# A change to a kernel

A Trainium2 kernel in Tile. Each change is traced through the code before it is run; then its result is given, and at the end why.

## The inputs

From the reference program:

~~~python
D_MODEL = 1024
BATCH = 1
SEQ = 256
DEPTH = 1
N_HEADS = 8
HEAD_DIM = 128
ATTN_WIDTH = N_HEADS * HEAD_DIM
CONV_WIDTH = 1024
CONV_K = 3
MOBA_BLOCK = 256
MOBA_TOPK = 3
Q_CHUNK = 8
N_BUCKETS = 32
MAX_DISTANCE = 128
EPS = 1e-6
IN_WIDTHS = (ATTN_WIDTH, ATTN_WIDTH, ATTN_WIDTH, ATTN_WIDTH,
             CONV_WIDTH, CONV_WIDTH, CONV_WIDTH, CONV_WIDTH,
             D_MODEL, D_MODEL)
IN_COLS = sum(IN_WIDTHS)
IN_OFFSETS = tuple(int(o) for o in np.cumsum(IN_WIDTHS)[:-1])
kernel_name = "moba_shortconv_gated_hybrid_layer"
_drawn_inputs = setup_inputs
def setup_inputs(seed: int = 0) -> dict:
    key = jax.random.key(seed)
    ks = jax.random.split(key, 13)
    nrm = jax.random.normal
    f32 = jnp.float32
    return {
        "x": nrm(ks[0], (BATCH, SEQ, D_MODEL), f32),
        "c": nrm(ks[1], (BATCH, D_MODEL), f32),
        "norm_g": 1.0 + 0.05 * nrm(ks[2], (DEPTH, D_MODEL), f32),
        "w_ada": 0.5 * D_MODEL ** -0.5 * nrm(ks[3], (DEPTH, D_MODEL, 3 * D_MODEL), f32),
        "b_ada": 0.1 * nrm(ks[4], (DEPTH, 3 * D_MODEL), f32),
        "w_in": D_MODEL ** -0.5 * nrm(ks[5], (DEPTH, D_MODEL, IN_COLS), f32),
        "conv_w": CONV_K ** -0.5 * nrm(ks[6], (DEPTH, CONV_K, CONV_WIDTH), f32),
        "w_o_attn": ATTN_WIDTH ** -0.5 * nrm(ks[7], (DEPTH, ATTN_WIDTH, D_MODEL), f32),
        "w_o_conv": CONV_WIDTH ** -0.5 * nrm(ks[8], (DEPTH, CONV_WIDTH, D_MODEL), f32),
        "w_out": D_MODEL ** -0.5 * nrm(ks[9], (DEPTH, D_MODEL, D_MODEL), f32),
        "rel_bias": 0.5 * nrm(ks[10], (N_BUCKETS, N_HEADS), f32),
        "final_g": 1.0 + 0.05 * nrm(ks[11], (D_MODEL,), f32),
    }
def setup_inputs(seed=0):
    import zlib
    import numpy as np
    out = dict(_drawn_inputs(seed))
    spreads = {}
    factors = {'norm_g': 3.329, 'rel_bias': 4.818}
    for name, (base, spread) in spreads.items():
        noise = np.random.default_rng([zlib.crc32(name.encode()), seed]).standard_normal(out[name].shape)
        drawn = base * np.exp(spread * noise) if base else spread * noise
        out[name] = __import__('jax').numpy.asarray(drawn.astype(out[name].dtype))
    for name, factor in factors.items():
        out[name] = (out[name] * factor).astype(out[name].dtype)
    return out
~~~

## The kernel

This version passes the check below. Parts that the changes do not touch are left out, as marked.

~~~python
import math
from contextlib import ExitStack
import numpy as np
import concourse.bass as bass
import concourse.tile as tile
from concourse import mybir
from concourse.masks import make_identity
from concourse._compat import with_exitstack
F32 = mybir.dt.float32
F32R = mybir.dt.float32r
AF = mybir.ActivationFunctionType
ALU = mybir.AluOpType
PSUM = bass.MemoryType.PSUM
P = 128
D = 1024
S = 256
NH = 8
KT = D // P
NT = 16
EPS = 1e-6
NEG = -1.0e30
BLK = {n: i * D for i, n in enumerate(("q", "k", "v", "ga", "cb", "cc", "cx", "gc", "ma", "mc"))}
WARM = 6
WARM2 = 3
HALF = 8
AHEAD = 3
EARLY = 2
CUTS = (384, 704, D)
UNITS = ([("ada", i) for i in range(KT)] + [("gate", i) for i in range(4)]
         + [("v", n, kh) for n in range(2) for kh in range(2)]
         + [(b, j) for b in ("cc", "cx", "cb", "ga", "gc") for j in range(4)]
         + [(b, n, kh) for b in ("ma", "mc", "oa", "oc", "wo") for n in range(2) for kh in range(2)])
UNIT = {key: i for i, key in enumerate(UNITS)}
@with_exitstack
def layer_kernel(ctx: ExitStack, tc, x, c, vec, wp_all, slab_all, onehot, final_g, out):
    nc = tc.nc
    x, out = x[0], out[0]
    const = ctx.enter_context(tc.tile_pool(name="const", bufs=1))
    big = ctx.enter_context(tc.tile_pool(name="big", bufs=1))
    wp = ctx.enter_context(tc.tile_pool(name="wp", bufs=3))
    tp = ctx.enter_context(tc.tile_pool(name="tp", bufs=2))
    ps = ctx.enter_context(tc.tile_pool(name="ps", bufs=1, space=PSUM))
    RAW_BUFS = 5
    ring, turn = list(range(8)), [0]
    def bank(name, at=None):
        if at is None:
            at = ring[turn[0] % len(ring)]
            turn[0] += 1
        return ps.tile([P, 512], F32, tag=f"b{at}", name=name)
    def raw_tile(shape, name):
        return wp.tile(shape, F32, tag="raw", name=name, bufs=RAW_BUFS)
    def load(key, name):
        t = raw_tile([P, 2048], name)
        nc.sync.dma_start(t, wp_all[UNIT[key]])
        return t
    def split(raw, shape, name, n=1, pin=lambda i: i):
        hi = wp.tile(shape, F32R, tag="hi", name=name + "h")
        lo = wp.tile(shape, F32R, tag="lo", name=name + "l")
        w = shape[1] // n
        for i in range(n):
            s = slice(i * w, (i + 1) * w)
            pin(nc.scalar.activation(hi[:, s], raw[:, s], AF.Copy))
            pin(nc.vector.tensor_sub(lo[:, s], raw[:, s], hi[:, s].bitcast(F32)))
        return hi, lo
    pin = tc.keep_in_program_order
    H = big.tile([P, KT, 512], F32R, tag="H", name="H")
    QK = big.tile([P, 2 * NH, S], F32, tag="QK", name="QK")
    V = big.tile([P, 2, D], F32, tag="V", name="V")
    xx = big.tile([P, 4, D], F32, tag="GA", name="xx")
    xnT = big.tile([P, KT, S], F32, tag="BI", name="xnT")
    wide = big.tile([P, 2 * D], F32, tag="W2", name="wide")
    csb, cs = wide[:, 0:D], wide[:, D:D + P]
    oneh, rv = wide[0:32, D + P:D + 4 * P + NH], wide[0:NH, D + 4 * P + NH:D + 7 * P + NH]
    crows = const.tile([KT, P], F32, name="crows")
    vecs = const.tile([56, P], F32, name="vecs")
    ident = const.tile([P, P], F32, name="ident")
    ones = const.tile([P, P], F32, name="ones")
    mhalf = const.tile([P, 1], F32, name="mhalf")
    vT = const.tile([P, 56], F32, name="vT")
    scs = const.tile([P, KT, 2], F32, name="scs")
    half = const.tile([P, 2], F32, name="half")
    msc = const.tile([P, KT], F32, name="msc")
    gcol = const.tile([P, KT], F32, name="gcol")
    adas, slabs, hfs, his, los = {}, {}, {}, {}, {}
    def load_ada(i, parts=range(2)):
        if i not in adas:
            adas[i] = big.tile([P, 2048], F32, tag=("AT", "YB", "V")[i % 3], name=f"ada{i}")
        unit = wp_all[UNIT["ada", i]]
        for s in parts:
            src = bass.AP(tensor=unit.tensor, offset=unit.offset + s * P * D, ap=[[D, P], [1, D]])
            pin(nc.sync.dma_start(adas[i][:, s * D:(s + 1) * D], src))
    def load_slab(i, h):
        if h == 0:
            slabs[i] = raw_tile([P, NT * P], f"slab{i}")
        cols = slice(HALF * P, NT * P) if h else slice(0, HALF * P)
        pin(nc.sync.dma_start(slabs[i][:, cols], slab_all[(2 * i + h) * P:(2 * i + h + 1) * P, :]))
    def load_ktile(i):
        load_slab(i, 0)
        if i + 1 < KT:
            load_ada(i + 1, range(1 if i == EARLY else 2))
        load_slab(i, 1)
        if i == EARLY:
            load_ada(i + 1, [1])
# ... lines 104 to 121 left out
    warmup = const.tile([P, 1], F32, name="warmup")
    pin(nc.scalar.activation(warmup, mhalf, AF.Sigmoid))
    wt = bank("wt")
    def warm(n):
        for _ in range(n):
            pin(nc.tensor.matmul(wt[:, 0:P], ones, ones, start=True, stop=True))
    def inv_rms(ms, name):
        r = tp.tile([P, 1], F32, tag="rs", name=name)
        pin(nc.gpsimd.tensor_tensor(r, ms, mhalf, op=ALU.pow))
        return r
    def bias(i, s):
        return msc[:, i:i + 1] if s else vT[:, 8 + 2 * i:9 + 2 * i]
    def first_dots(a):
        for s in range(2):
            src = adas[0][:, a * D + s * 512:a * D + (s + 1) * 512]
            pin(nc.vector.tensor_tensor_reduce(src, src, pc[a], vT[:, 0:1] if s else 1.0,
                                               half[:, s:s + 1] if a else bias(0, s), ALU.mult, ALU.add,
                                               scs[:, 0, s:s + 1] if a else half[:, s:s + 1]))
    def wide_dot(i, parts=range(2)):
        for s in parts:
            src = adas[i][:, s * D:(s + 1) * D]
            pin(nc.vector.tensor_tensor_reduce(src, src, csb, vT[:, i:i + 1] if s else 1.0, bias(i, s),
                                               ALU.mult, ALU.add, scs[:, i, s:s + 1]))
    def modulated(i, dst):
        pin(nc.scalar.activation(dst, xnT[:, i, :], AF.Identity, scale=scs[:, i, 1:2], bias=scs[:, i, 0:1]))
    def full_h(i):
        hfs[i] = tp.tile([P, S], F32, tag="low", name=f"hf{i}", bufs=4)
        modulated(i, hfs[i])
    def high_h(i):
        modulated(i, H[:, i, 0:S])
    def low_h(i):
        pin(nc.vector.tensor_sub(H[:, i, S:2 * S], hfs[i], H[:, i, 0:S].bitcast(F32)))
    def span(h):
        return range(h * HALF, (h + 1) * HALF)
    def split_slab(i, h):
        if i not in his:
            his[i] = wp.tile([P, NT * P], F32R, tag="hi", name=f"slab{i}h")
            los[i] = wp.tile([P, NT * P], F32R, tag="lo", name=f"slab{i}l")
        js = span(h)
        cols = slice(js[0] * P, (js[-1] + 1) * P)
        pin(nc.scalar.activation(his[i][:, cols], slabs[i][:, cols], AF.Copy))
    def low_slab(i, h, n=1):
        js = span(h)
        w = len(js) * P // n
        for c0 in range(js[0] * P, (js[-1] + 1) * P, w):
            cols = slice(c0, c0 + w)
            pin(nc.vector.tensor_sub(los[i][:, cols], slabs[i][:, cols], his[i][:, cols].bitcast(F32)))
    def passes(i, acc, order):
        for w, x, js, last in order:
            for j in js:
                pin(nc.tensor.matmul(acc[j // 2][:, (j % 2) * S:(j % 2 + 1) * S], w[i][:, j * P:(j + 1) * P], x,
                                     start=(i == 0 and j // 2 not in opened), stop=(i == KT - 1 and last == 1),
                                     skip_group_check=True))
                opened.add(j // 2)
    def xn_trans(t, k):
        c0 = (k % 2) * S + t * P
        pin(nc.tensor.transpose(px[k // 2][:, c0:c0 + P], xx[:, t, k * P:(k + 1) * P], ident))
    ss = tp.tile([P, 2], F32, name="ss")
# ... lines 180 to 183 left out
    def broadcast(n):
        for k in range(4 * n, 4 * n + 4):
            col = ident[:, k:k + 1]
            row = bass.AP(tensor=col.tensor, offset=col.offset, ap=[col.ap[0], [0, P]])
            pin(nc.tensor.matmul(pc[n][:, (k % 4) * P:(k % 4 + 1) * P], row, cs, start=True, stop=True))
    def csb_part(n):
        pin(nc.vector.tensor_copy(csb[:, n * 512:(n + 1) * 512], pc[n]))
    def xn_pair(g):
        return xnT[:, 2 * g:2 * g + 2, :].rearrange("p a b -> p (a b)")
# ... lines 193 to 205 left out
    r0 = inv_rms(ss[:, 0:1], "r0")
    pin(nc.scalar.activation(flat[:, 2 * D + 1:3 * D + 2], flat[:, D:2 * D + 1], AF.Square, scale=D ** -0.5,
                             accum_out=ss[:, 1:2]))
    r1 = inv_rms(ss[:, 1:2], "r1")
    quarters = [slice(q * S, (q + 1) * S) for q in range(4)]
    for cols in quarters[0:2]:
        pin(nc.scalar.activation(xx[:, 1, cols], xx[:, 1, cols], AF.Copy, scale=r1))
    pin(nc.gpsimd.tensor_scalar_mul(xx[:, 1, quarters[2]], xx[:, 1, quarters[2]], r1))
    first_dots(0)
    pin(nc.vector.tensor_scalar_mul(xx[:, 0, :], xx[:, 0, :], r0))
# ... lines 216 to 219 left out
    def xn_group(g, t):
        for k in range(2 * g, 2 * g + 2):
            xn_trans(t, k)
    for g in range(4):
        xn_group(g, 0)
    warm(WARM2)
    for g in range(4):
        xn_group(g, 1)
    hfs[0] = tp.tile([P, S], F32, tag="low", name="hf0", bufs=4)
    pin(nc.scalar.activation(hfs[0], px[0][:, 0:S], AF.Identity, scale=scs[:, 0, 1:2], bias=scs[:, 0, 0:1]))
    pin(nc.scalar.activation(H[:, 0, 0:S], hfs[0], AF.Copy))
    pin(nc.scalar.activation(xnT[:, 1, :], px[0][:, S:], AF.Copy))
    pin(nc.scalar.activation(rv[:, 127:], pb[:, 127:], AF.Copy))
    low_h(0)
    split_slab(0, 1)
    acc = [bank(f"acc{j}") for j in range(4)]
    opened = set()
    pin(nc.vector.tensor_copy(xn_pair(1), px[1]))
    for g in (2, 3):
        pin(nc.scalar.activation(xn_pair(g), px[g], AF.Copy))
    acc += [bank(f"acc{j}") for j in range(4, 8)]
    rvd = tc.dram_tile([NH, 3 * P], F32, name="rvd")
    pin(nc.gpsimd.dma_start(rvd, rv))
    for i in range(KT):
        if i + AHEAD < KT:
            load_ktile(i + AHEAD)
        if i:
            split_slab(i, 1)
        if i == EARLY:
            wide_dot(i + 1, [0])
            low_slab(i, 1)
            wide_dot(i + 1, [1])
        else:
            if i + 1 < KT:
                wide_dot(i + 1)
            low_slab(i, 1)
        a, b = span(0), span(1)
        hh, hl = H[:, i, 0:S], H[:, i, S:2 * S]
        order = ((his, hh, a, 0), (los, hh, a, 0), (his, hl, a, 1)) if i else ((slabs, hfs[0], a, 0),)
        passes(i, acc, order + ((his, hh, b, 0), (his, hl, b, 0), (los, hh, b, 1)))
        if i + 2 < KT:
# ... lines 261 to 265 left out
        elif i + 1 < KT:
# ... lines 267 to 270 left out
            low_h(i + 1)
    def evac(j, on_vector):
        h = 2 * j % NH
        dst = QK.rearrange("p (h w) s -> p h w s", w=2)[:, h:h + 2, 2 * j // NH, :]
        src = acc[j].rearrange("p (a b) -> p a b", a=2)
        scale = float(P) ** -0.5 if 2 * j < NH else 1.0
        if not on_vector:
            pin(nc.scalar.activation(dst, src, AF.Copy, scale=scale))
        elif 2 * j < NH:
            pin(nc.vector.tensor_scalar_mul(dst, src, scale))
        else:
            pin(nc.vector.tensor_copy(dst, src))
    def vsplit(kh):
        raw = load(("v", 0, kh), f"wv0{kh}").rearrange("p (k n) -> p k n", k=4)
        return split(raw, [P, 4, 512], f"v0{kh}", 2, pin)
    v0 = []
    for j in range(NT // 2):
        if j < 2:
            evac(j, j == 0)
            v0.append(vsplit(j))
        else:
            evac(j, j % 2 == 1)
    BI = big.tile([P, NH, 256], F32, tag="BI", name="BI")
    nc.scalar.dma_start(BI, bass.AP(tensor=rvd.tensor, offset=rvd.offset, ap=[[1, P], [3 * P, NH], [1, 256]]))
    def fold(a, dst, name):
        low = tp.tile([P, S], F32, tag="low", name="low" + name, bufs=4)
        nc.scalar.activation(low, a[:, S:], AF.Copy)
        nc.vector.tensor_add(dst, a[:, 0:S], low)
    def tmp(tag, name, bufs=2):
        return tp.tile([P, 2, S], F32, tag=tag, name=name, bufs=bufs)
    def unit(key, rhs, dst):
        name = f"{key[0]}{key[1]}"
        raw = load(key, "w" + name).rearrange("p (k n) -> p k n", k=KT)
        hi, lo = split(raw, [P, KT, 256], name)
        for t in range(2):
            a = bank(f"a{name}{t}")
            cols = slice(t * P, (t + 1) * P)
            for k in range(KT):
                nc.tensor.matmul(a, hi[:, k, cols], rhs[:, k, :], start=(k == 0), stop=False)
            for k in range(KT):
                nc.tensor.matmul(a[:, S:], lo[:, k, cols], rhs[:, k, 0:S], start=False, stop=(k == KT - 1))
            fold(a, dst[:, t, :], f"{name}{t}")
        return dst
    def put(src, dst, j, pin=lambda i: i):
        pin(nc.scalar.activation(dst[:, 2 * j:2 * j + 2, 0:S], src, AF.Copy))
        pin(nc.vector.tensor_sub(dst[:, 2 * j:2 * j + 2, S:], src, dst[:, 2 * j:2 * j + 2, 0:S].bitcast(F32)))
    def rows_mm(a, xs, t, hi, lo, k0, cols, first, last):
        for k4 in range(4):
            k = k0 + k4
            xh = xs[:, k, t * P:(t + 1) * P]
            xl = xs[:, k, S + t * P:S + (t + 1) * P]
            nc.tensor.matmul(a, xh, hi[:, k4, cols], start=(first and k4 == 0), stop=False, skip_group_check=True)
            nc.tensor.matmul(a, xh, lo[:, k4, cols], start=False, stop=False, skip_group_check=True)
            nc.tensor.matmul(a, xl, hi[:, k4, cols], start=False, stop=(last and k4 == 3), skip_group_check=True)
    def rows_half(blk, n, xs, ready=None):
        a = [bank(f"a{blk}{n}{t}") for t in range(2)]
        for kh in range(2):
            if ready:
                hi, lo = ready[kh]
            else:
                raw = load((blk, n, kh), f"w{blk}{n}{kh}").rearrange("p (k n) -> p k n", k=4)
                hi, lo = split(raw, [P, 4, 512], f"{blk}{n}{kh}")
            for t in range(2):
                rows_mm(a[t], xs, t, hi, lo, 4 * kh, slice(0, 512), kh == 0, kh == 1)
        return a
    for n in range(2):
        av = rows_half("v", n, H, None if n else v0)
        for t in range(2):
            nc.scalar.activation(V[:, t, 512 * n:512 * (n + 1)], av[t], AF.Copy)
    def gate_part(i):
        t = load(("gate", i), f"gate{i}")
        for b in range(2):
            src = t[:, b * D:(b + 1) * D]
            d = 2 * i + b
            nc.vector.tensor_tensor_reduce(src, src, csb, 1.0, vT[:, 24 + d:25 + d], ALU.mult, ALU.add, gcol[:, d:d + 1])
    AT = big.tile([P, NH, S], F32, tag="AT", name="AT")
    softmax, weights = {}, {}
    AX = big.tile([P, 3, 1536], F32R, tag="GA", name="AX")
    def hi_lo(i, c0, w, a):
        return [AX[:, i, c0 + s * a * w:c0 + (s + 1) * a * w].rearrange("p (a w) -> p a w", a=a) for s in range(2)]
    def put_halves(dst, src):
        hi, lo = dst
        nc.scalar.activation(hi, src, AF.Copy)
        nc.vector.tensor_sub(lo, src, hi.bitcast(F32))
    def heads_of(i):
        return range(2 * i, 2 * i + 2)
    def att_prep(i):
        qk = QK.rearrange("p (h a) b -> p h (a b)", a=2)[:, 2 * i:2 * i + 2, P:]
        put_halves(hi_lo(i % 2, 0, 3 * P, 2), qk)
    def att_scores(i):
        his, los = hi_lo(i % 2, 0, 3 * P, 2)
        pS = [bank(f"pS{h}") for h in heads_of(i)]
        for a, h in zip(pS, heads_of(i)):
            nc.tensor.matmul(a[:, 0:P], QK[:, 2 * h, 0:P], QK[:, 2 * h + 1, 0:P], start=True, stop=True)
        for g in range(2):
            (qh, kh), (ql, kl) = ((t[:, g, 0:P], t[:, g, P:]) for t in (his, los))
            for j, (q, k) in enumerate(((qh, kh), (qh, kl), (ql, kh))):
                nc.tensor.matmul(pS[g][:, P:384], q, k, start=(j == 0), stop=(j == 2))
        E = tp.tile([P, 2, 384], F32, tag="L", name=f"L{i}", bufs=1)
        mx = tp.tile([P, 12], F32, tag="mx", name=f"mx{i}")
        rr = tp.tile([P, 4], F32, tag="rr", name=f"rr{i}")
        blocks = [(g, 2 * g + b, slice(b * P, P + 2 * b * P)) for g in range(2) for b in range(2)]
        for g, j, cols in blocks:
            rows = BI[:, 2 * i + g, 0:cols.stop - cols.start][:, ::-1]
            nc.vector.tensor_tensor_reduce(E[:, g, cols], pS[g][:, cols], rows, 1.0, -3.0e38, ALU.add, ALU.max,
                                           mx[:, j:j + 1])
        nc.vector.tensor_scalar_mul(mx[:, 4:8], mx[:, 0:4], -1.0)
# ... lines 378 to 384 left out
    def att_trans(i):
        put_halves(hi_lo(2, 0, S, 1), V[:, 0:1, 2 * i * P:2 * (i + 1) * P])
        ET = tp.tile([P, 2, P], F32, tag="ET", name=f"ET{i}", bufs=1)
        pT = [bank(f"pT{h}") for h in heads_of(i)]
        for g in range(2):
            for b in range(3):
                cols = slice(b * P, (b + 1) * P)
                nc.tensor.transpose(pT[g][:, cols], softmax[i][:, g, cols], ident)
        his, los = hi_lo(2, 2 * S, S, 2)
        for g in range(2):
            put_halves((his[:, g], los[:, g]), pT[g][:, 0:S])
            nc.scalar.activation(ET[:, g], pT[g][:, S:384], AF.Copy)
        weights[i] = ET
    def att_out(i):
        pO = bank(f"pO{i}")
        (vh, vl), (eh, el) = hi_lo(2, 0, S, 1), hi_lo(2, 2 * S, S, 2)
        for g in range(2):
            cols = slice(g * P, (g + 1) * P)
            for j, (v, e) in enumerate(((vh, eh), (vh, el), (vl, eh))):
                pin(nc.tensor.matmul(pO[:, g * S:(g + 1) * S], v[:, 0, cols], e[:, g], start=(g == j == 0),
                                     stop=False, skip_group_check=True))
        for g, h in enumerate(heads_of(i)):
            pin(nc.tensor.matmul(pO[:, g * S + P:(g + 1) * S], V[:, 1, h * P:(h + 1) * P], weights[i][:, g],
                                 start=False, stop=(g == 1), skip_group_check=True))
        nc.scalar.activation(AT[:, 2 * i:2 * i + 2, :].rearrange("p a b -> p (a b)"), pO, AF.Copy)
    YB = big.tile([P, KT, S], F32, tag="YB", name="YB")
    slots = [[] for _ in range(14)]
    for i in range(NH // 2):
        slots[max(3 * i - 2, 0)].append((att_prep, i))
        slots[3 * i].append((att_scores, i))
        slots[3 * i + 3].append((att_trans, i))
        slots[13 if 2 * i + 2 == NH else 3 * i + 6].append((att_out, i))
    def run_slot(i):
        for f, h in slots[i]:
            f(h)
    n = 0
    for j in range(4):
        cc = unit(("cc", j), H, tmp("cc", f"cc{j}"))
        run_slot(n)
        n += 1
        cx = unit(("cx", j), H, tmp("cx", f"cx{j}"))
        run_slot(n)
        nc.vector.tensor_mul(cc, cc, cx)
        y = tmp("y", f"y{j}")
        for t in range(2):
            i = 2 * j + t
            nc.scalar.activation(y[:, t, :], cc[:, t, :], AF.Copy, scale=vT[:, 48 + i:49 + i])
            nc.vector.scalar_tensor_tensor(y[:, t, 1:], cc[:, t, 0:S - 1], vT[:, 40 + i:41 + i], y[:, t, 1:],
                                           op0=ALU.mult, op1=ALU.add)
            nc.vector.scalar_tensor_tensor(y[:, t, 2:], cc[:, t, 0:S - 2], vT[:, 32 + i:33 + i], y[:, t, 2:],
                                           op0=ALU.mult, op1=ALU.add)
        n += 1
        gate_part(j)
        cb = unit(("cb", j), H, tmp("cx", f"cb{j}"))
        nc.vector.tensor_mul(YB[:, 2 * j:2 * j + 2, :], cb, y)
        run_slot(n)
        n += 1
    GA = big.tile([P, KT, 512], F32R, tag="GA", name="GA")
    GC = big.tile([P, KT, 512], F32R, tag="QK", name="GC")
    def gated(blk, src, dst, j):
        g = unit((blk, j), H, tmp("cc", f"{blk}{j}"))
        sg = tmp("y", f"s{blk}{j}")
        nc.scalar.activation(sg, g, AF.Silu)
        nc.vector.tensor_mul(sg, sg, src[:, 2 * j:2 * j + 2, :])
        put(sg, dst, j)
    def rows_tile(blk, n, kh, xs, a):
        raw = load((blk, n, kh), f"w{blk}{n}{kh}").rearrange("p (k n) -> p k n", k=4)
        hi, lo = split(raw, [P, 4, 512], f"{blk}{n}{kh}")
        for t in range(2):
            rows_mm(a[t], xs, t, hi, lo, 4 * kh, slice(0, 512), kh == 0, kh == 1)
    def pair(blk, n):
        return [bank(f"a{blk}{n}{t}") for t in range(2)]
    def add_on(t, key):
        pin(nc.gpsimd.dma_start(t, wp_all[UNIT[key]], accum_op=ALU.add))
    def combos(x, name, tags):
        f = raw_tile([P, 2048], "f" + name).rearrange("p (k n) -> p k n", k=KT)
        nc.vector.tensor_add(f, x[:, :, 0:S].bitcast(F32), x[:, :, S:].bitcast(F32))
        out = {}
        def quarter(t, kh):
            return f[:, 4 * kh:4 * kh + 4, t * P:(t + 1) * P]
        def combo(i, op, a, b, tag):
            v = tp.tile([P, 4, P], F32, tag=tag, name=f"v{name}{i}", bufs=2)
            op(v, a, b)
            dst = homes[i // 3][:, i % 2]
            nc.scalar.activation(dst[:, :, 0:P], v, AF.Copy)
            nc.vector.tensor_sub(dst[:, :, P:], v, dst[:, :, 0:P].bitcast(F32))
            out[i] = dst
            return v
        homes = [big.tile([P, 2, 4, S], F32R, tag=tag, name=f"sx{name}{tag}") for tag in tags]
        v1 = combo(1, nc.vector.tensor_sub, quarter(1, 0), quarter(1, 1), "cx")
        combo(0, nc.vector.tensor_sub, quarter(0, 0), quarter(1, 0), "cc")
        v2 = combo(3, nc.vector.tensor_sub, v1, quarter(0, 0), "y")
        combo(4, nc.vector.tensor_add, v2, quarter(0, 1), "cx")
        return {3: out[0], 1: out[1], 2: out[3], 4: out[4]}
    class Seven:
        def __init__(self, blk, x, sink, home):
            self.blk, self.x, self.sink, self.home = blk, x, sink, home
        def key(self, r, c):
            return (self.blk, c - 1, r - 1)
        def begin(self):
            self.sum = big.tile([P, 2048], F32, tag=self.home, name=self.blk + "sum")
            pin(nc.gpsimd.dma_start(self.sum, wp_all[UNIT[self.key(1, 2)]]))
            add_on(self.sum, self.key(2, 2))
        def begin_first(self):
            self.first = load(self.key(1, 2), self.blk + "t1")
            add_on(self.first, self.key(1, 1))
        def product(self, a, raw, name, start, s=0, t=0, kh=0):
            hi, lo = split(raw.rearrange("p (k n) -> p k n", k=4), [P, 4, 512], self.blk + name)
            for k in range(4):
                if s:
                    xh, xl = self.sx[s][:, k, 0:P], self.sx[s][:, k, P:]
                else:
                    xh = self.x[:, 4 * kh + k, t * P:(t + 1) * P]
                    xl = self.x[:, 4 * kh + k, S + t * P:S + (t + 1) * P]
                for i, (w, xp) in enumerate(((hi, xh), (lo, xh), (hi, xl))):
                    nc.tensor.matmul(a, xp, w[:, k], start=(start and k == i == 0), stop=(k == 3 and i == 2),
                                     skip_group_check=True)
        def quad(self, name):
            return tp.tile([P, 512], F32, tag="q", name=self.blk + name, bufs=3)
        def kept(self, a, name):
            t = self.quad(name)
            nc.scalar.activation(t, a, AF.Copy)
            return t
        def load(self, r, c):
            return load(self.key(r, c), f"w{self.blk}{r}{c}")
        def p7(self):
            self.b = bank(self.blk + "B", 1)
            self.product(self.b, self.sum, "p7", True, s=3)
            self.q7 = self.kept(self.b, "q7")
            add_on(self.sum, self.key(1, 1))
        def p5(self):
            self.c = bank(self.blk + "C", 2)
            self.product(self.c, self.first, "p5", True, s=1)
        def p1(self):
            self.a = bank(self.blk + "A", 0)
            self.product(self.a, self.load(1, 1), "p1", True, t=0, kh=0)
            self.q1 = self.kept(self.a, "q1")
        def p6(self):
            self.product(self.b, self.sum, "p6", False, s=2)
            u3 = self.quad("u3")
            nc.vector.tensor_add(u3, self.b, self.q1)
            nc.vector.tensor_sub(self.q7, u3, self.q7)
            nc.vector.tensor_sub(u3, self.c, u3)
            self.sink(1, 1, u3)
        def p2(self):
            self.w21 = self.load(2, 1)
            self.product(self.a, self.w21, "p2", False, t=0, kh=1)
            self.sink(0, 0, self.a)
        def p4(self):
            nc.vector.tensor_add(self.sum, self.sum, self.w21)
            self.product(self.b, self.sum, "p4", False, t=1, kh=1)
            nc.vector.tensor_add(self.q1, self.b, self.q1)
            self.sink(1, 0, self.q1)
        def p3(self):
            self.product(self.c, self.load(2, 2), "p3", False, s=4)
            nc.vector.tensor_sub(self.q7, self.c, self.q7)
            self.sink(0, 1, self.q7)
    def part(x, t, n):
        return x[:, t, 512 * n:512 * (n + 1)]
    def to_gate(t, n, v):
        nc.scalar.activation(part(SC, t, n), v, AF.Sigmoid)
    def to_merge(t, n, v):
        nc.vector.tensor_mul(part(SC, t, n), part(SC, t, n), v)
    banks = {}
    def tile(blk, n, kh):
        if kh == 0:
            banks[blk] = pair(blk, n)
        a = banks[blk]
        rows_tile(blk, n, kh, GA if blk == "oa" else H, a)
        if kh and blk == "ma":
            for t in range(2):
                nc.scalar.activation(part(SA, t, n), a[t], AF.Sigmoid)
        elif kh:
            for t in range(2):
                pin(nc.vector.tensor_mul(part(SA, t, n), part(SA, t, n), a[t]))
    mc, oc = Seven("mc", H, to_gate, "W2"), Seven("oc", GC, to_merge, "V")
    mc.begin()
    ring[:] = range(3, 8)
    turn[0] = 4
    for j in range(4):
        gated("gc", YB, GC, j)
        if j < 2:
            run_slot(n + j)
        if j == 1:
            pgt = bank("pgt")
            nc.tensor.transpose(pgt[0:KT, 0:P], gcol, ident)
            grow = tp.tile([KT, P], F32, tag="mx", name="grow")
            nc.scalar.activation(grow, pgt[0:KT, 0:P], AF.Copy)
            gd = tc.dram_tile([KT, P], F32, name="gd")
            nc.scalar.dma_start(gd, grow)
            mc.begin_first()
            mc.sx = combos(H, "h", ("V", "BI"))
    SC = big.tile([P, 2, D], F32, tag="YB", name="SC")
    gated("ga", AT, GA, 0)
    mc.p7()
    gated("ga", AT, GA, 1)
    mc.p5()
    oc.begin()
    gated("ga", AT, GA, 2)
    mc.p1()
    mc.p6()
    gated("ga", AT, GA, 3)
    SA = big.tile([P, 2, D], F32, tag="AT", name="SA")
    mc.p2()
    tile("ma", 0, 0)
    mc.p4()
    oc.begin_first()
    tile("ma", 0, 1)
    mc.p3()
    oc.sx = combos(GC, "c", ("W2", "BI"))
    tile("ma", 1, 0)
    oc.p7()
    tile("ma", 1, 1)
    oc.p5()
    tile("oa", 0, 0)
    oc.p1()
    oc.p6()
    tile("oa", 0, 1)
    oc.p2()
    oc.p4()
    gf = big.tile([P, 2 * D], F32, tag="V", name="gf")
    gb, fg = gf[:, 0:D], gf[:, D:]
    pin(nc.gpsimd.dma_start(gb, bass.AP(tensor=gd.tensor, offset=gd.offset, ap=[[0, P], [1, D]])))
    def joined(n, ts=range(2)):
        for t in ts:
            pin(nc.vector.tensor_add(part(SA, t, n), part(SA, t, n), part(SC, t, n)))
    joined(0)
    oc.p3()
    M = big.tile([P, KT, 512], F32R, tag="H", name="M")
    wo = {}
    def wo_raw(n, kh):
        return load(("wo", n, kh), f"wo{n}{kh}").rearrange("p (k n) -> p k n", k=4)
    def gated_rows(raw):
        g = gb[:, 512:]
        g = bass.AP(tensor=g.tensor, offset=g.offset, ap=[g.ap[0], [0, 4], g.ap[1]])
        pin(nc.vector.tensor_mul(raw, raw, g))
    def wo_split(n, kh, raw, pin=lambda i: i):
        wo[n, kh] = split(raw, [P, 4, 512], f"o{n}{kh}", 1, pin)
    MR = SA
    def turned(n):
        for j in range(2 * n, 2 * n + 2):
            pm = bank(f"pm{j}")
            for k in range(2 * j, 2 * j + 2):
                for t in range(2):
                    c0 = (k % 2) * S + t * P
                    nc.tensor.transpose(pm[:, c0:c0 + P], MR[:, t, k * P:(k + 1) * P], ident)
            put(pm.rearrange("p (a b) -> p a b", a=2), M, j, pin)
# ... lines 632 to 636 left out
    turn[0] = 2
    raws = [wo_raw(i // 2, i % 2) for i in range(3)]
    gated_rows(raws[2])
    for kh in range(2):
        wo_split(0, kh, raws[kh])
    XR = big.tile([P, 2, D], F32, tag="W2", name="XR")
    for t in range(2):
        for c0 in (0, 512):
            nc.sync.dma_start(XR[:, t, c0:c0 + 512], x[t * P:(t + 1) * P, c0:c0 + 512])
    TT = big.tile([P, 2, D], F32, tag="BI", name="TT")
    SQ = big.tile([P, 2, 512], F32, tag="YB", name="SQ")
    nc.sync.dma_start(fg, bass.AP(tensor=final_g.tensor, offset=final_g.offset, ap=[[0, P], [1, D]]))
    s8 = const.tile([P, 8], F32, name="s8")
    def preset(name, at, t, cols):
        a = bank(name, at)[:, 0:cols.stop - cols.start]
        pin(nc.scalar.activation(a, XR[:, t, cols], AF.Copy))
        return a
    def square(src, t, slot):
        w = src.shape[-1]
        pin(nc.scalar.activation(SQ[:, t, 0:w], src, AF.Square, scale=D ** -0.5, accum_out=s8[:, slot:slot + 1]))
    def gain(src, t, cols):
        pin(nc.vector.tensor_mul(TT[:, t, cols], src, fg[:, cols]))
    def summed(name, slot, base):
        ms = tp.tile([P, 1], F32, tag="ms", name=name)
        pin(nc.vector.scalar_tensor_tensor(ms, s8[:, slot:slot + 1], EPS, s8[:, base:base + 1], op0=ALU.add,
                                           op1=ALU.add))
        return ms
    def root(ms, t, power=None):
        r = tp.tile([P, 1], F32, tag="rs", name=f"rf{t}")
        nc.gpsimd.tensor_tensor(r, ms, mhalf if power is None else power, op=ALU.pow)
        return r
    def store(q, t, c0, c1):
        q.dma_start(out[t * P:(t + 1) * P, c0:c1], TT[:, t, c0:c1])
    half = const.tile([P, 1], F32, name="half")
# ... lines 671 to 673 left out
    held = [preset("ao2", 0, 0, upper[0]), preset("ao3", 1, 1, upper[1]), last[:, 0:S]]
# ... lines 675 to 677 left out
    for kh in range(2):
# ... lines 679 to 693 left out
    def output(i, kh):
        cols = slice(upper[i].start - 512, upper[i].stop - 512)
        rows_mm(held[i], M, int(i > 0), *wo[1, kh], 4 * kh, cols, False, kh == 1)
# ... lines 697 to 711 left out
    ms = tp.tile([P, 1], F32, tag="ms", name="ms2")
# ... lines 713 to 715 left out
    for c0, c1 in zip(CUTS, CUTS[1:]):
# ... lines 717 to 720 left out
_BUCKET_START = list(range(17)) + [19, 21, 24, 27, 31, 35, 40, 46, 52, 59, 67, 77, 87, 99, 113]
def _onehot():
    e = np.zeros((32, 384), np.float32)
    for dist in range(256):
        b = max(i for i in range(32) if _BUCKET_START[i] <= dist)
        e[b, 127 + dist] = 1.0
    return e
def _cols(w, c0):
    return w[:, c0:c0 + 256].reshape(KT, P, 256).transpose(1, 0, 2).reshape(P, 2048)
def _rows(w, c0, kh):
    return w[kh * 512:(kh + 1) * 512, c0:c0 + 512].reshape(4, P, 512).transpose(1, 0, 2).reshape(P, 2048)
def _halves(w):
    return w.reshape(P, 2, D).transpose(1, 0, 2).reshape(P, 2048)
def _ada(w, cols, cuts):
    t = [w[:, c0:c0 + P].T for c0 in cols]
    return np.concatenate([h[:, a * 512:b * 512] for a, b in zip(cuts, cuts[1:]) for h in t], axis=1)
# ... lines 737 to 740 left out
    for key in UNITS:
        blk = key[0]
# ... lines 743 to 746 left out
        elif blk in ("v", "ma", "mc"):
            units.append(_rows(w_in, BLK[blk] + 512 * key[1], key[2]))
        elif blk in w_o:
# ... lines 750 to 758 left out
def kernel(**inputs):
# ... lines 760 to 763 left out
    for name, a in _layout({n: np.asarray(a) for n, a in inputs.items()}).items():
        a = np.ascontiguousarray(a)
        arrays[f"in_{name}_dram"] = a
        args.append(nc.dram_tensor(f"in_{name}_dram", a.shape, mybir.dt.from_np(a.dtype), kind="ExternalInput").ap())
    args.append(nc.dram_tensor("out_0_dram", (1, S, D), F32, kind="ExternalOutput").ap())
# ... lines 769 to 773 left out
~~~

## The check

Each version is built for the chip and then run in the instruction-level simulator with its race detector on. The run must end, and the outputs must be finite and agree with the reference within bounds. A version can fail by a data race, a semaphore race, a deadlock, NaN or inf, wrong values, a read of memory that it has not written, or a refusal by the build. The simulator fills memory that was never written with NaN and refuses most reads of bytes that still belong to an earlier tile. Tile gives a tile its slot at its first write; tiles of one tag take their slots in the order in which the code first writes them, while other ready work may be reordered; a deadlock over slots is found when the kernel is built.

## Change 1, to the kernel above

~~~diff
--- before.py
+++ after.py
@@ -40,15 +40,18 @@
     wp = ctx.enter_context(tc.tile_pool(name="wp", bufs=3))
     tp = ctx.enter_context(tc.tile_pool(name="tp", bufs=2))
     ps = ctx.enter_context(tc.tile_pool(name="ps", bufs=1, space=PSUM))
-    RAW_BUFS = 5
+    raw_ring = list(range(5))
     ring, turn = list(range(8)), [0]
     def bank(name, at=None):
         if at is None:
             at = ring[turn[0] % len(ring)]
             turn[0] += 1
         return ps.tile([P, 512], F32, tag=f"b{at}", name=name)
-    def raw_tile(shape, name):
-        return wp.tile(shape, F32, tag="raw", name=name, bufs=RAW_BUFS)
+    def raw_tile(shape, name, at=None, dtype=F32):
+        if at is None:
+            at = raw_ring.pop(0)
+            raw_ring.append(at)
+        return wp.tile(shape, dtype, tag=f"r{at}", name=name, bufs=1)
     def load(key, name):
         t = raw_tile([P, 2048], name)
         nc.sync.dma_start(t, wp_all[UNIT[key]])
@@ -69,7 +72,8 @@
     xx = big.tile([P, 4, D], F32, tag="GA", name="xx")
     xnT = big.tile([P, KT, S], F32, tag="BI", name="xnT")
     wide = big.tile([P, 2 * D], F32, tag="W2", name="wide")
-    csb, cs = wide[:, 0:D], wide[:, D:D + P]
+    quads = big.tile([P, 3 * 512], F32, tag="Q6", name="quads")
+    csb, cs = quads[:, 0:D], wide[:, D:D + P]
     oneh, rv = wide[0:32, D + P:D + 4 * P + NH], wide[0:NH, D + 4 * P + NH:D + 7 * P + NH]
     crows = const.tile([KT, P], F32, name="crows")
     vecs = const.tile([56, P], F32, name="vecs")
@@ -145,7 +149,7 @@
     def modulated(i, dst):
         pin(nc.scalar.activation(dst, xnT[:, i, :], AF.Identity, scale=scs[:, i, 1:2], bias=scs[:, i, 0:1]))
     def full_h(i):
-        hfs[i] = tp.tile([P, S], F32, tag="low", name=f"hf{i}", bufs=4)
+        hfs[i] = xnT[:, i, :]
         modulated(i, hfs[i])
     def high_h(i):
         modulated(i, H[:, i, 0:S])
@@ -225,7 +229,7 @@
     warm(WARM2)
     for g in range(4):
         xn_group(g, 1)
-    hfs[0] = tp.tile([P, S], F32, tag="low", name="hf0", bufs=4)
+    hfs[0] = xnT[:, 0, :]
     pin(nc.scalar.activation(hfs[0], px[0][:, 0:S], AF.Identity, scale=scs[:, 0, 1:2], bias=scs[:, 0, 0:1]))
     pin(nc.scalar.activation(H[:, 0, 0:S], hfs[0], AF.Copy))
     pin(nc.scalar.activation(xnT[:, 1, :], px[0][:, S:], AF.Copy))
@@ -240,9 +244,15 @@
     acc += [bank(f"acc{j}") for j in range(4, 8)]
     rvd = tc.dram_tile([NH, 3 * P], F32, name="rvd")
     pin(nc.gpsimd.dma_start(rvd, rv))
+    def add_on(t, key):
+        pin(nc.gpsimd.dma_start(t, wp_all[UNIT[key]], accum_op=ALU.add))
     for i in range(KT):
         if i + AHEAD < KT:
             load_ktile(i + AHEAD)
+        if i + AHEAD == KT:
+            vsum = big.tile([P, 2048], F32, tag="W2", name="vsum")
+            pin(nc.sync.dma_start(vsum, wp_all[UNIT["v", 1, 0]]))
+            add_on(vsum, ("v", 0, 0))
         if i:
             split_slab(i, 1)
         if i == EARLY:
@@ -280,17 +290,37 @@
             pin(nc.vector.tensor_scalar_mul(dst, src, scale))
         else:
             pin(nc.vector.tensor_copy(dst, src))
-    def vsplit(kh):
-        raw = load(("v", 0, kh), f"wv0{kh}").rearrange("p (k n) -> p k n", k=4)
-        return split(raw, [P, 4, 512], f"v0{kh}", 2, pin)
-    v0 = []
     for j in range(NT // 2):
-        if j < 2:
-            evac(j, j == 0)
-            v0.append(vsplit(j))
+        if j == 0:
+            evac(j, True)
+            raw = load(("v", 0, 0), "wv11").rearrange("p (k n) -> p k n", k=4)
+            v11 = split(raw, [P, 4, 512], "vp1", 2, pin)
         else:
             evac(j, j % 2 == 1)
-    BI = big.tile([P, NH, 256], F32, tag="BI", name="BI")
+    def quarter(f, t, kh):
+        return f[:, 4 * kh:4 * kh + 4, t * P:(t + 1) * P]
+    def combine(f):
+        f00, f01, f10, f11 = (quarter(f, t, kh) for t in range(2) for kh in range(2))
+        nc.vector.tensor_sub(f11, f10, f11)
+        nc.vector.tensor_sub(f10, f00, f10)
+        nc.vector.tensor_sub(f00, f11, f00)
+        nc.vector.tensor_add(f01, f00, f01)
+    def put_halves(dst, src):
+        hi, lo = dst
+        nc.scalar.activation(hi, src, AF.Copy)
+        nc.vector.tensor_sub(lo, src, hi.bitcast(F32))
+    COMBO = {1: (1, 1), 2: (0, 0), 3: (1, 0), 4: (0, 1)}
+    def combo_halves(f, homes):
+        out = {}
+        for s, dst in homes:
+            out[s] = dst[:, :, 0:P], dst[:, :, P:]
+            put_halves(out[s], quarter(f, *COMBO[s]))
+        return out
+    combine(xnT)
+    VX = big.tile([P, 4, 4, S], F32R, tag="GA", name="VX")
+    vsx = combo_halves(xnT, [(s, VX[:, i]) for i, s in enumerate((1, 4, 2, 3))])
+    raw_ring.remove(4)
+    BI = raw_tile([P, NH, 256], "BI", 4)
     nc.scalar.dma_start(BI, bass.AP(tensor=rvd.tensor, offset=rvd.offset, ap=[[1, P], [3 * P, NH], [1, 256]]))
     def fold(a, dst, name):
         low = tp.tile([P, S], F32, tag="low", name="low" + name, bufs=4)
@@ -322,36 +352,58 @@
             nc.tensor.matmul(a, xh, hi[:, k4, cols], start=(first and k4 == 0), stop=False, skip_group_check=True)
             nc.tensor.matmul(a, xh, lo[:, k4, cols], start=False, stop=False, skip_group_check=True)
             nc.tensor.matmul(a, xl, hi[:, k4, cols], start=False, stop=(last and k4 == 3), skip_group_check=True)
-    def rows_half(blk, n, xs, ready=None):
-        a = [bank(f"a{blk}{n}{t}") for t in range(2)]
-        for kh in range(2):
-            if ready:
-                hi, lo = ready[kh]
-            else:
-                raw = load((blk, n, kh), f"w{blk}{n}{kh}").rearrange("p (k n) -> p k n", k=4)
-                hi, lo = split(raw, [P, 4, 512], f"{blk}{n}{kh}")
-            for t in range(2):
-                rows_mm(a[t], xs, t, hi, lo, 4 * kh, slice(0, 512), kh == 0, kh == 1)
-        return a
-    for n in range(2):
-        av = rows_half("v", n, H, None if n else v0)
-        for t in range(2):
-            nc.scalar.activation(V[:, t, 512 * n:512 * (n + 1)], av[t], AF.Copy)
+    def product(a, raw, name, xs, start, ready=None):
+        hi, lo = ready or split(raw.rearrange("p (k n) -> p k n", k=4), [P, 4, 512], name)
+        for k in range(4):
+            xh, xl = (v[:, k, :] for v in xs)
+            for i, (w, xp) in enumerate(((hi, xh), (lo, xh), (hi, xl))):
+                nc.tensor.matmul(a, xp, w[:, k], start=(start and k == i == 0), stop=(k == 3 and i == 2),
+                                 skip_group_check=True)
+    def own(x, t, kh):
+        return tuple(x[:, 4 * kh:4 * kh + 4, c0 + t * P:c0 + (t + 1) * P] for c0 in (0, S))
+    VQ = big.tile([P, 3, 512], F32, tag="AT", name="VQ")
+    vb = [ps.tile([P, 512], F32, tag=f"b{i}", name=f"v{c}") for i, c in enumerate("ABC")]
+    def v_at(t, n):
+        return V[:, t, 512 * n:512 * (n + 1)]
+    def v1():
+        product(vb[0], None, "vp1", own(H, 0, 0), True, v11)
+        nc.scalar.activation(VQ[:, 1], vb[0], AF.Copy)
+    def v5():
+        product(vb[2], vsum, "vp5", vsx[1], True)
+        nc.scalar.activation(VQ[:, 0], vb[2], AF.Copy)
+        add_on(vsum, ("v", 1, 1))
+    held = {}
+    def v3():
+        held["raw"] = load(("v", 1, 1), "wv22")
+        held["at"] = raw_ring.pop()
+        product(vb[2], held["raw"], "vp3", vsx[4], False)
+        add_on(held["raw"], ("v", 1, 0))
+    def v6():
+        product(vb[1], vsum, "vp6", vsx[2], True)
+        nc.vector.tensor_add(VQ[:, 2], vb[1], VQ[:, 1])
+        nc.vector.tensor_sub(VQ[:, 0], VQ[:, 0], VQ[:, 1])
+        nc.vector.tensor_sub(v_at(0, 1), vb[2], VQ[:, 2])
+    def v7():
+        product(vb[1], held["raw"], "vp7", vsx[3], False)
+        raw_ring.append(held["at"])
+        nc.vector.tensor_sub(v_at(1, 1), VQ[:, 0], vb[1])
+    def v2():
+        raw = load(("v", 0, 1), "wv21")
+        product(vb[0], raw, "vp2", own(H, 0, 1), False)
+        nc.scalar.activation(v_at(0, 0), vb[0], AF.Copy)
+        nc.vector.tensor_add(vsum, vsum, raw)
+    def v4():
+        product(vb[1], vsum, "vp4", own(H, 1, 1), False)
+        nc.vector.tensor_add(v_at(1, 0), vb[1], VQ[:, 1])
     def gate_part(i):
         t = load(("gate", i), f"gate{i}")
         for b in range(2):
             src = t[:, b * D:(b + 1) * D]
             d = 2 * i + b
             nc.vector.tensor_tensor_reduce(src, src, csb, 1.0, vT[:, 24 + d:25 + d], ALU.mult, ALU.add, gcol[:, d:d + 1])
-    AT = big.tile([P, NH, S], F32, tag="AT", name="AT")
     softmax, weights = {}, {}
-    AX = big.tile([P, 3, 1536], F32R, tag="GA", name="AX")
     def hi_lo(i, c0, w, a):
         return [AX[:, i, c0 + s * a * w:c0 + (s + 1) * a * w].rearrange("p (a w) -> p a w", a=a) for s in range(2)]
-    def put_halves(dst, src):
-        hi, lo = dst
-        nc.scalar.activation(hi, src, AF.Copy)
-        nc.vector.tensor_sub(lo, src, hi.bitcast(F32))
     def heads_of(i):
         return range(2 * i, 2 * i + 2)
     def att_prep(i):
@@ -410,19 +462,35 @@
     YB = big.tile([P, KT, S], F32, tag="YB", name="YB")
     slots = [[] for _ in range(14)]
     for i in range(NH // 2):
-        slots[max(3 * i - 2, 0)].append((att_prep, i))
-        slots[3 * i].append((att_scores, i))
-        slots[3 * i + 3].append((att_trans, i))
-        slots[13 if 2 * i + 2 == NH else 3 * i + 6].append((att_out, i))
+        slots[2 * i + 3].append((att_prep, i))
+        slots[2 * i + 4].append((att_scores, i))
+        slots[2 * i + 6].append((att_trans, i))
+        slots[13 if 2 * i + 2 == NH else 2 * i + 8].append((att_out, i))
+    early = {-1: [v1], 0: [v5], 1: [v3], 2: [v6], 3: [v7, v2], 4: [v4]}
     def run_slot(i):
         for f, h in slots[i]:
             f(h)
+    def run_early(i):
+        for f in early.get(i, ()):
+            f()
     n = 0
+    run_early(-1)
+    ring[:] = range(3, 8)
+    turn[0] = 0
     for j in range(4):
+        if j == 2:
+            ring[:] = [*range(3, 8), *range(3)]
+            turn[0] = 0
         cc = unit(("cc", j), H, tmp("cc", f"cc{j}"))
+        run_early(n)
+        if n == 3:
+            AX = big.tile([P, 3, 1536], F32R, tag="GA", name="AX")
         run_slot(n)
         n += 1
         cx = unit(("cx", j), H, tmp("cx", f"cx{j}"))
+        run_early(n)
+        if n == 4:
+            AT = big.tile([P, NH, S], F32, tag="AT", name="AT")
         run_slot(n)
         nc.vector.tensor_mul(cc, cc, cx)
         y = tmp("y", f"y{j}")
@@ -434,9 +502,11 @@
             nc.vector.scalar_tensor_tensor(y[:, t, 2:], cc[:, t, 0:S - 2], vT[:, 32 + i:33 + i], y[:, t, 2:],
                                            op0=ALU.mult, op1=ALU.add)
         n += 1
-        gate_part(j)
+        if j > 1:
+            gate_part(j - 2)
         cb = unit(("cb", j), H, tmp("cx", f"cb{j}"))
         nc.vector.tensor_mul(YB[:, 2 * j:2 * j + 2, :], cb, y)
+        run_early(n)
         run_slot(n)
         n += 1
     GA = big.tile([P, KT, 512], F32R, tag="GA", name="GA")
@@ -454,8 +524,6 @@
             rows_mm(a[t], xs, t, hi, lo, 4 * kh, slice(0, 512), kh == 0, kh == 1)
     def pair(blk, n):
         return [bank(f"a{blk}{n}{t}") for t in range(2)]
-    def add_on(t, key):
-        pin(nc.gpsimd.dma_start(t, wp_all[UNIT[key]], accum_op=ALU.add))
     def combos(x, name, tags):
         f = raw_tile([P, 2048], "f" + name).rearrange("p (k n) -> p k n", k=KT)
         nc.vector.tensor_add(f, x[:, :, 0:S].bitcast(F32), x[:, :, S:].bitcast(F32))
@@ -475,7 +543,8 @@
         combo(0, nc.vector.tensor_sub, quarter(0, 0), quarter(1, 0), "cc")
         v2 = combo(3, nc.vector.tensor_sub, v1, quarter(0, 0), "y")
         combo(4, nc.vector.tensor_add, v2, quarter(0, 1), "cx")
-        return {3: out[0], 1: out[1], 2: out[3], 4: out[4]}
+        return {s: (out[i][:, :, 0:P], out[i][:, :, P:]) for s, i in ((3, 0), (1, 1), (2, 3), (4, 4))}
+    turn3 = [0]
     class Seven:
         def __init__(self, blk, x, sink, home):
             self.blk, self.x, self.sink, self.home = blk, x, sink, home
@@ -489,18 +558,11 @@
             self.first = load(self.key(1, 2), self.blk + "t1")
             add_on(self.first, self.key(1, 1))
         def product(self, a, raw, name, start, s=0, t=0, kh=0):
-            hi, lo = split(raw.rearrange("p (k n) -> p k n", k=4), [P, 4, 512], self.blk + name)
-            for k in range(4):
-                if s:
-                    xh, xl = self.sx[s][:, k, 0:P], self.sx[s][:, k, P:]
-                else:
-                    xh = self.x[:, 4 * kh + k, t * P:(t + 1) * P]
-                    xl = self.x[:, 4 * kh + k, S + t * P:S + (t + 1) * P]
-                for i, (w, xp) in enumerate(((hi, xh), (lo, xh), (hi, xl))):
-                    nc.tensor.matmul(a, xp, w[:, k], start=(start and k == i == 0), stop=(k == 3 and i == 2),
-                                     skip_group_check=True)
+            product(a, raw, self.blk + name, self.sx[s] if s else own(self.x, t, kh), start)
         def quad(self, name):
-            return tp.tile([P, 512], F32, tag="q", name=self.blk + name, bufs=3)
+            turn3[0] += 1
+            c0 = turn3[0] % 3 * 512
+            return quads[:, c0:c0 + 512]
         def kept(self, a, name):
             t = self.quad(name)
             nc.scalar.activation(t, a, AF.Copy)
@@ -566,14 +628,18 @@
         if j < 2:
             run_slot(n + j)
         if j == 1:
-            pgt = bank("pgt")
-            nc.tensor.transpose(pgt[0:KT, 0:P], gcol, ident)
-            grow = tp.tile([KT, P], F32, tag="mx", name="grow")
-            nc.scalar.activation(grow, pgt[0:KT, 0:P], AF.Copy)
-            gd = tc.dram_tile([KT, P], F32, name="gd")
-            nc.scalar.dma_start(gd, grow)
             mc.begin_first()
-            mc.sx = combos(H, "h", ("V", "BI"))
+            homes = (big.tile([P, 2, 4, S], F32R, tag="V", name="sxV"),
+                     raw_tile([P, 2, 4, S], "sxR", 4, F32R))
+            mc.sx = combo_halves(xnT, [(s, homes[i // 2][:, i % 2]) for i, s in enumerate((3, 1, 2, 4))])
+        if j < 2:
+            gate_part(2 + j)
+    pgt = bank("pgt")
+    nc.tensor.transpose(pgt[0:KT, 0:P], gcol, ident)
+    grow = tp.tile([KT, P], F32, tag="mx", name="grow")
+    nc.scalar.activation(grow, pgt[0:KT, 0:P], AF.Copy)
+    gd = tc.dram_tile([KT, P], F32, name="gd")
+    nc.scalar.dma_start(gd, grow)
     SC = big.tile([P, 2, D], F32, tag="YB", name="SC")
     gated("ga", AT, GA, 0)
     mc.p7()
@@ -591,6 +657,7 @@
     oc.begin_first()
     tile("ma", 0, 1)
     mc.p3()
+    raw_ring.append(4)
     oc.sx = combos(GC, "c", ("W2", "BI"))
     tile("ma", 1, 0)
     oc.p7()
~~~

### Trace

1. Hunks in order.
- `raw_tile`: tag "raw" (5 bufs) becomes tags r0..r4, one buf each, chosen by `raw_ring`.
- New `quads` [P,1536] F32, tag Q6; `csb` moves into it.
- `full_h` and `hfs[0]`: `hfs[i]` becomes the view `xnT[:, i, :]`.
- K loop: `add_on` moves up; at i = 5, `vsum` (tag W2) gets v(1,0) plus v(0,0).
- Evac loop: only `v11` is split; `combine(xnT)`; `VX` on tag GA; `BI` moves to r4.
- `rows_half` is replaced by v1..v7 on banks b0..b2; `VQ` on tag AT.
- Slot table, `early`, bank ring, later creation of `AX` and `AT`, later `gate_part`.
- `Seven.quad` returns views of `quads`; `mc.sx` comes from `xnT`, homes V and r4; r4 rejoins the ring after `mc.p3()`.

2. Is modulation applied twice? `modulated` reads `xnT[:, i, :]`. `full_h(i)` now writes the same bytes in place, and `high_h(i)` is `modulated(i, H[:, i, 0:S])`. If `full_h(i)` precedes `high_h(i)`, the high half holds scale·(scale·x+b)+b. Then `low_h` gives lo = hf − hi, large, and the missing lo·lo product matters. If `high_h` comes first, it reads the raw value and both are right. The calls are in lines 261 to 270, which are left out; the diff does not change them. For i = 0, `hfs[0]` is written from `px[0]` and H is copied from it, which is correct. This point stays open on the printed lines.

3. Is all of `xnT` written before `combine`? Row 0 comes from the `hfs[0]` activation, row 1 from `px[0][:, S:]`, and rows 2 to 7 from `xn_pair(1..3)`. `low_h(i)` needs `hfs[i]` for every i, so `full_h` covers 1 to 7. `combine` follows the last `low_h` in trace order, on the same tile.

4. Who writes `V`? `V = big.tile(..., tag="V")` is declared early, and ada 2 and ada 5 share tag V. V takes its slot at first write, now in `v6`, after ada5's last `wide_dot`. The quarters are (0,1) in v6 at n=2, (1,1) and (0,0) at n=3, and (1,0) at n=4. The first read is `att_trans(0)` in slot 6, after all four writes.

5. The algebra of `combine`. Let A11, A12, A21, A22 be quarter (t,kh) and B(kh,n) the weights. Key ("v", n, kh) gives B11=(0,0), B12=(1,0), B21=(0,1), B22=(1,1).
- f11 = A21−A22 = S1.
- f10 = A11−A21 = S3.
- f00 = S1−A11 = S2.
- f01 = S2+A12 = S4 = A21−A22−A11+A12.

`COMBO` maps 1→(1,1), 2→(0,0), 3→(1,0), 4→(0,1). This agrees with the old `combos`.

6. The V products.
- v1: P1 = A11·B11, into `VQ[:,1]`.
- v5: vsum = B12+B11, P5 = S1(B11+B12), into `VQ[:,0]`; then vsum += B22.
- v3: bank C = P5+P3, with P3 = S4·B22; raw becomes B22+B12.
- v6: P6 = S2(B11+B12+B22); V(0,1) = P5+P3−P6−P1.
 - B11: S1−S2−A11 = 0.
 - B12: S1−S2 = A11.
 - B22: S4−S2 = A12.
- v7: bank B = P6+S3(B12+B22); V(1,1) = P5−P1−B.
 - B11: S1−A11−S2 = 0.
 - B12: S1−S2−S3 = A21.
 - B22: −S2−S3 = A22.
- v2: V(0,0) = P1+A12·B21, correct; vsum gains B21.
- v4: V(1,0) = P6+P7+A22·(B11+B12+B21+B22)+P1.
 - B11: S2+A22+A11 = A21.
 - B12: S2+S3+A22 = 0.
 - B22: 0.
 - B21: A22.

All four quarters come out right.

7. Banks. b0..b2 are kept out of the ring while j < 2 (`ring[:] = range(3, 8)`). They return at j == 2, after v4 at n=4. Each bank's first matmul has `start=True`; later products accumulate after a synchronised read, which the Trainium skill's page "PSUM — Partial Sum Buffer" allows mid-group. `vb` first writes wait for the evacuations of acc 0..7, traced earlier.

8. Tags GA, AT and W2.
- GA: xx, then VX (last read in v7, n=3), then `AX`. `run_early(3)` precedes the `AX` creation and slot 3's `att_prep(0)`.
- AT: `VQ` is last read in v4; `AT` is first written by `att_out(0)` in slot 8.
- W2: `wide` is last read by the `rvd` DMA, before the loop. `csb` has left it, so `vsum` can take the slot at i = 5. `mc.sum` follows after v4.

9. AX reuse in the new schedule. Prep is in slots 3, 5, 7, 9; scores in 4, 6, 8, 10; trans in 6, 8, 10, 12; out in 8, 10, 12, 13. `AX[:, 2]` and the single-buffer `ET` are written by trans(i) and read by out(i). The list for slot 8 is built in order of i: out(0), trans(1), scores(2). So out(0) precedes trans(1). Slot 10 runs out(1), trans(2), scores(3), and slot 12 runs out(2), trans(3). `E` has tag L with bufs=1; slot 6 runs trans(0) before scores(1), so E0 is released first. Lines 378 to 384 are left out.

10. Raw slots.
- `raw_ring.remove(4)` comes before `BI`; the earlier r4 tenant is a slab or `wv11`, whose splits are already traced.
- In v3 the slot just used is last in the ring; `pop()` withholds it until v7, so three slots rotate meanwhile.
- After `mc.begin_first()` (j=1) takes slot s, the ring has 4 slots. Loads before `mc.p5()`: gate3, gc2, gc3, then ga0 lands on s.

11. Following that count. The ring order after `first` is a, b, c, s. `gate_part(3)` takes a, gc2 takes b, gc3 takes c, and `gated("ga", AT, GA, 0)` takes s. `mc.first` is read only in `mc.p5()`, traced after ga0, p7 and ga1. The ga0 load must wait for the release of `first`, that is, for p5's split. `gate_part(2 + j)` does run at j=1, since `if j < 2` stands after the `begin_first` block, so the count holds. In the old code five slots came from a free pool, so nothing forced this collision.

12. Is that a cycle? p5's split writes tiles of tags "hi" and "lo". Tiles of one tag are first written in code order: ga0h, p7h, ga1h, then p5h. ga0h needs the ga0 raw load; that load needs slot s; slot s needs p5's split to read `first`; p5h cannot be written before ga0h. The chain closes on itself on every schedule. Was `first` held this way by a mechanism like `held`? `begin_first` calls plain `load`, with no `pop`.

13. Remaining places.
- `quad`: q7 takes column 512, which overlaps `csb`. Its last reader, `gate_part(3)`, is traced earlier. q1 takes 1024 and u3 takes 0, all distinct; oc repeats the pattern.
- `sxR` on r4 follows `BI`'s last read in slot 10.
- `oc.first` is followed by ma01, fc and ma10 before ma11 and `oc.p5()`. The ring a,b,c,s becomes b,c,s,a, then gains 4; fc takes b, ma10 takes c, ma11 takes s, the same collision a second time.
- SBUF: `quads` adds 6 KiB while tag "q" (3×2 KiB) goes, so growth is small.

14. Weighing. The V algebra, banks and attention slots close. Step 2 is undecided and would show only in values at run time. The slot cycle of steps 11 and 12 rests on printed lines and on the stated first-write order, and a deadlock over slots is found at build, ahead of any value. The forecast is a deadlock at the ga0 load on the slot that `mc.first` holds.

Verdict before the run: it deadlocks (chance of passing: 14 in 100).

### Result

The version deadlocked.

~~~text
DeadlockException: Deadlock detected!
Tile wga0_1925 (needed by I-1926, InstDMACopy from kernel.py::57) is waiting for a slot of tag 'r0' of pool 'wp' (bufs=1); all of that tag's slots are held by mct1_1796.
Tile woc11_2490 (needed by I-2491, InstDMACopy from kernel.py::57) is waiting for a slot of tag 'r4' of pool 'wp' (bufs=1); all of that tag's slots are held by sxR_1800.
Tile wmc21_2212 (needed by I-2213, InstDMACopy from kernel.py::57) is waiting for a slot of tag 'r2' of pool 'wp' (bufs=1); all of that tag's slots are held by wga1_1996.
Tile wma00_2233 (needed by I-2234, InstDMACopy from kernel.py::57) is waiting for a slot of tag 'r1' of pool 'wp' (bufs=1); all of that tag's slots are held by wga2_2068.
Tile oct1_2282 (needed by I-2283, InstDMACopy from kernel.py::57) is waiting for a slot of tag 'r3' of pool 'wp' (bufs=1); all of that tag's slots are held by wmc11_2120.
If the tiles on a line above must be live at the same time, raise bufs= for their tag or give some of them another tag.
  line 836, in kernel: with tile.TileContext(nc) as tc:
~~~

## Trying a fix

Steps 11 and 12 found it: `mct1_1796` holds r0, which `wga0_1925` awaits; the other four lines likely follow from that. Step 13's second collision recurs, but `ma10` meets `oct1` on r3. Each `first` needs its slot withheld until `p5`, as `held` does.

~~~diff
--- before.py
+++ after.py
@@ -557,4 +557,5 @@
         def begin_first(self):
             self.first = load(self.key(1, 2), self.blk + "t1")
+            self.at = raw_ring.pop()
             add_on(self.first, self.key(1, 1))
         def product(self, a, raw, name, start, s=0, t=0, kh=0):
@@ -578,4 +579,5 @@
             self.c = bank(self.blk + "C", 2)
             self.product(self.c, self.first, "p5", True, s=1)
+            raw_ring.append(self.at)
         def p1(self):
             self.a = bank(self.blk + "A", 0)
~~~

Three slots now rotate while `mc.first` lives, so ga0 and ga1 take slots already split. For `oc.first`, three rotate until r4 joins; fc, ma10 and ma11 avoid it. `w21` sees at most one load before `p4`, and r4 returns after `mc.p3`. SBUF is unchanged. What remains is step 2: if the left-out lines call `full_h` before `high_h` for a row, values go wrong, but the reverse order is likely. Chance of passing: 85 in 100.

The patched version passed the check.

The check passes, so the slot deadlock is gone. No run tested the pop for `oc` alone, and the patched version was not run on a chip.

The patch cures the fault and keeps the whole change. It gives up one slot of rotation while each `first` lives.

One phrase of the forecast is wrong: "ga0 and ga1 take slots already split". ga0 takes r2, whose gate3 tile `gate_part(3)` reduces and never splits. Step 2's order was a guess at left-out lines.

## Why change 1 failed

The deciding rule is the check's own: tiles of one tag are first written in the order in which the code writes them. The "hi" tile of the split in `mc.p5()`, which would free `mct1`'s slot, therefore cannot go ahead of ga0's "hi" tile, and that one needs the load that waits for the slot.

In the passing kernel the same plain `load` in `begin_first` was safe: with `bufs=RAW_BUFS` one tag had five slots, and a load took any freed one.

On a chip. The build stops while the instructions are being ordered, so no program exists and nothing reaches a chip.

The trace in hindsight. Steps 11 and 12 decided it; the message gives a, b, c, s as r2, r1, r3, r0.

Step 13 is false in "fc takes b, ma10 takes c, ma11 takes s": it skips the load of (2, 2) in `mc.p3()`. With `oct1` on r3, ma01 takes r0, that load r2, fc r1, and ma10 lands on r3. This second collision is real by count but was not run alone. The patched version withholds that slot too.

Step 7 is false in "wait for the evacuations of acc 0..7": the first write to each of b0..b2 waits only for the one accumulator that held that bank.

Steps 2, 3 and 9 rested on left-out lines. The patched version keeps the in-place `full_h` and passes, which settles step 2 in the simulator.

To carry over. When a multi-buffer tag is replaced by single-slot tags dealt round robin, count the ring forward from each long-lived tile's load to its last read, including loads inside helper methods. If the ring returns to that slot first, and the new load's consumer precedes that read on a shared tag, the build deadlocks.
